# Transformer layer with two gated attention branches and product-key expert retrieval

A Trainium2 kernel in raw Bass, and a series of changes to it. Each change is traced through the code, then its result is given.

The kernel streams weight blocks of 2048 columns through two slots; ACT and Pool split the blocks into a high and a low part, except that the vector engine forms the low part of the first block, and the tensor engine forms three products per operand pair. After the two attention branches, the gated mix and the output projection, `h` holds the residual in SBUF. The expert part computes key scores, takes the top 16 per head on the vector engine, and runs 128 `down` tiles, which ACT copies out of PSUM, Pool scales by `rstd_h` and ACT passes through Gelu. Gate matrices are built from one-hot products and stored to DRAM, then multiplied into the Gelu results for the `up` blocks, which the vector engine adds to `h`. Buffers sit at fixed SBUF offsets and share bytes over time, and counting semaphores such as `quarters`, `down_out`, `pre_ready`, `sall` and `g_sb` order the engines.

## The inputs

The reference program's inputs, by name, type and shape:

~~~text
x: float32 [1, 512, 2048]
norm1_gain: float32 [1, 2048]
w_in: float32 [1, 2048, 8704]
b_gate: float32 [1, 4096]
q_norm_a: float32 [1, 64]
k_norm_a: float32 [1, 64]
attn_sinks: float32 [1, 16]
q_norm_b: float32 [1, 64]
k_norm_b: float32 [1, 64]
rel_bias: float32 [1, 16, 320]
w_branch_a: float32 [1, 1024, 2048]
w_branch_b: float32 [1, 1024, 2048]
w_out: float32 [1, 2048, 2048]
norm2_gain: float32 [1, 2048]
peer_w_query: float32 [1, 2048, 2048]
peer_sub_keys1: float32 [1, 8, 128, 128]
peer_sub_keys2: float32 [1, 8, 128, 128]
peer_down: float32 [1, 16384, 2048]
peer_up: float32 [1, 16384, 2048]
~~~

## The kernel

This version passes the check below. Parts that the changes do not touch are left out, as marked.

~~~python
import numpy as np
import concourse.bass as bass
from concourse import mybir
from contextlib import ExitStack
D = 2048
S = 512
P = 128
CT = D // P
TT = S // P
HD = 64
EPS = 1e-6
A_PAIRS = 8
B_PAIRS = 8
A_QW, A_KVW, B_W = 1024, 256, 1024
N_GATE = 2 * CT
HEADS = 8
TOPK = 16
KEYS = 128
EXPERT_TILES = 128
GROUPS = EXPERT_TILES // 4
B_PRE = 0
B_ATT_A = 5
B_ATT_B = B_ATT_A + 4 * 7
B_EPI = B_ATT_B + 4 * 8
B_BRANCH = B_EPI + 3
B_OUT = B_BRANCH + 16
B_QUERY = B_OUT + 16
B_DOWN = B_QUERY + 16
B_UP = B_DOWN + EXPERT_TILES
N_BLOCKS = B_UP + 4 * GROUPS
DOWN_TOPK = 11
GATE_GROUPS = 16
GT = S // GATE_GROUPS
MAIN, AUX, SC, TR, YB = 0, 2, 3, 5, 7
F32, F32R, U32 = mybir.dt.float32, mybir.dt.float32r, mybir.dt.uint32
ACT = mybir.ActivationFunctionType
ALU = mybir.AluOpType
AX = mybir.AxisListType.X
C_G1, C_G2, C_BG, C_QA, C_KA, C_QB, C_KB, C_SINK, C_EPS, N_COLS = 0, 16, 32, 64, 65, 66, 67, 68, 84, 85
def need(eng, sem, value):
    if not (isinstance(value, int) and value <= 0):
        eng.wait_ge(sem, value)
def repeat(eng, n, body, first=0):
    body(first)
    if n - first == 2:
        body(first + 1)
    elif n - first > 2:
        with eng.Fori(first + 1, n) as i:
            body(i)
def build(nc, x_t, w_stream, small, keys_t, rel_ext, consts, out):
    ctx = ExitStack()
    with ctx:
        sem = lambda name: ctx.enter_context(nc.semaphore(name))
        K = 1024
        BASE = 16512
        def at(name, kb, cols, dt=F32):
            return nc.alloc_sbuf_tensor_at(name, [P, cols], dt, offset=BASE + int(kb * K))
        raw = [at(f"w_raw{s}", 8 * s, 2048) for s in range(2)]
        whi = [at(f"w_hi{s}", 16 + 8 * s, 2048, F32R) for s in range(2)]
        wlo = [at(f"w_lo{s}", 32 + 8 * s, 2048, F32R) for s in range(2)]
        cst = at("cst", 48, 4 * 128)
        ident, head_ones, rot_t, ones = (cst[:, 128 * k:128 * k + 128] for k in range(4))
        mask_a = at("mask_a", 51, 256)
        iota = at("iota", 52, 128)
        cols = at("cols", 52.5, N_COLS)
        qscaled = at("qscaled", 52.875, 2)
        xn_hi, xn_lo = at("xn_hi", 53, CT * S, F32R), at("xn_lo", 85, CT * S, F32R)
        y_hi, y_lo = at("y_hi", 53, CT * S, F32R), at("y_lo", 85, CT * S, F32R)
        h = at("h", 53, CT * S)
        s_all = at("s_all", 149, TT * 16 * KEYS)
        gate_buf = at("gate_buf", 149, KEYS * GT)
        oh2 = [at(f"oh2_{s}", 165 + 2 * s, 512, F32R) for s in range(2)]
        oh1 = at("oh1", 169, 512)
        g_oh = [at(f"g_oh_{s}", 171 + 4 * s, 1024, F32R) for s in range(2)]
        g_first = at("g_first", 196, 512)
        g_part = [at(f"g_part{s}", kb, 512) for s, kb in enumerate((179, 205))]
        act_hi = [at(f"act_hi{s}", 149 + 8 * s, 4 * S, F32R) for s in range(2)]
        act_lo = [at(f"act_lo{s}", 165 + 8 * s, 4 * S, F32R) for s in range(2)]
        x_raw = at("x_raw", 117, CT * S)
        y_all = at("y_all", 117, CT * S)
        mix_hi, mix_lo = at("mix_hi", 117, CT * S, F32R), at("mix_lo", 149, CT * S, F32R)
        hn_hi, hn_lo = at("hn_hi", 85, CT * S, F32R), at("hn_lo", 117, CT * S, F32R)
        q_st, k_st, q_at, k_at = (at(n, 149 + 2 * k, S) for k, n in enumerate(["q_st", "k_st", "q_at", "k_at"]))
        v_raw, v_st, v_at = (at(n, 157 + 2 * k, S) for k, n in enumerate(["v_raw", "v_st", "v_at"]))
        g_raw = [at(f"g_raw{s}", 163 + 2 * s, S) for s in range(3)]
        sq, var, rst, newt = (at(n, 169 + 2 * k, S) for k, n in enumerate(["sq", "var", "rst", "newt"]))
        cos, sin = at("cos", 177, S), at("sin", 179, S)
        ka = [at(f"ka{g}", 181 + 2 * g, S) for g in range(2)]
        va = [at(f"va{g}", 185 + 2 * g, S) for g in range(2)]
        bias = [at(f"bias{s}", 189 + 2 * s, S) for s in range(2)]
        sc = [at(f"scores{s}", 193 + 2 * s, S) for s in range(2)]
        pt = [at(f"probs_t{s}", 197 + 2 * s, S) for s in range(2)]
        rope_t = at("rope_t", 201, S)
        x_sq = [at(f"x_sq{s}", 193 + 2 * s, S) for s in range(4)]
        eps_x, rstd_x = at("eps_x", 203, S), at("rstd_x", 205, S)
        mx, negm, psm, esk, rcp = (at(n, 207 + k / 32, 2) for k, n in enumerate(["mx", "negm", "psm", "esk", "rcp"]))
        g_in = [at(f"g_in{s}", 181 + 4 * s, 2 * S) for s in range(4)]
        m1 = [at(f"m1_{s}", 197 + 2 * s, S) for s in range(2)]
        m2 = [at(f"m2_{s}", 201 + 2 * s, S) for s in range(2)]
        ss2, sq2, diag = (at(n, 181 + 2 * k, S) for k, n in enumerate(["ss2", "sq2", "diag"]))
        mean2, root2, newt2 = (at(n, 203 + k / 32, TT) for k, n in enumerate(["mean2", "root2", "newt2"]))
        keys = at("keys", 191, 16 * KEYS)
        q_sb = [at(f"q_sb{s}", 199 + 2 * s, S) for s in range(2)]
        rstd_h = at("rstd_h", 50, S)
        gel_all = at("gel_all", 181, 4 * S)
        gel = [gel_all[:, S * s:S * (s + 1)] for s in range(4)]
        tk_in, tk_m, cand, cand_m, eq, prod = (
            at(n, 189 + k, 256) for k, n in enumerate(["tk_in", "tk_m", "cand", "cand_m", "eq", "prod"]))
        tk_v, tk_i = at("tk_v", 195, 32), at("tk_i", 195.125, 32, U32)
        tk_if, top_v = at("tk_if", 195.25, 32), at("top_v", 195.375, 16)
        top_p, top_a, top_b = (at(n, 195.5 + k / 16, 16, U32) for k, n in enumerate(["top_p", "top_a", "top_b"]))
        top_f = at("top_f", 195.75, 32)
        i1_all, i2_all, tv_all = (at(n, 196 + 2 * k, S) for k, n in enumerate(["i1_all", "i2_all", "tv_all"]))
        tv_sum, tv_rec = at("tv_sum", 202, 32), at("tv_rec", 202.25, 32)
        i1_t, i2_t = at("i1_t", 189, S), at("i2_t", 191, S)
        gt_hi, gt_lo = at("gt_hi", 193, S), at("gt_lo", 203, S)
        gel_in = [at("gel_in0", 189, 4 * S), at("gel_in1", 117, 4 * S)]
        g_exp = [at("g_exp0", 197, 4 * S), at("g_exp1", 125, 4 * S)]
        ps = ctx.enter_context(nc.psum_tensor("ps", [P, 8, 512], F32))
        bias_skew = nc.dram_tensor("bias_skew", [16, P * 640], F32).ap()
        gate_dram = nc.dram_tensor("gate_dram", [N_GATE, P, S], F32).ap()
        gel_dram = nc.dram_tensor("gel_dram", [GROUPS, P, 4 * S], F32).ap()
        g_dram = nc.dram_tensor("g_dram", [GATE_GROUPS, P, KEYS * GT], F32).ap()
# ... lines 124 to 149 left out
        hhi_ready, hlo_ready, rstd_h_ready = sem("h_hi_ready"), sem("h_lo_ready"), sem("h_rstd_ready")
        down_out, pre_ready = sem("down_out_of_psum"), sem("down_scaled")
        keys_in, qsb_ready, ks_mm, sall = sem("keys_in"), sem("query_sb"), sem("key_scores_mm"), sem("key_scores")
        gel_done, gel_out = sem("gelu_done"), sem("gelu_stored")
# ... lines 154 to 160 left out
        def raw_count(base, j, i, per=4):
            return 16 * ((base + j) // 2 + 1) + 8 * per * i
        def skewed(head):
            return bias_skew[head, 127:127 + P * 639].rearrange("(p c) -> p c", c=639)[:, 0:512]
        @block.sync
        def _(sp):
            def load_x(k):
                sp.dma_start(x_raw[:, 2048 * k:2048 * (k + 1)], x_t[:, 2048 * k:2048 * (k + 1)]).then_inc(s_x[k], 16)
# ... lines 169 to 174 left out
            def load(i):
                for s in range(2):
                    need(sp, hi_ready, 2 * i + s - 1)
                    need(sp, lo_ready, 2 * i + s - 1)
                    src = w_stream[2 * i + s] if isinstance(i, int) else w_stream[bass.ds(2 * i + s, 1)].rearrange("a p c -> (a p) c")
                    sp.dma_start(raw[s][:, :], src).then_inc(raw_in[s], 16)
# ... lines 181 to 186 left out
        def _(pool):
            def split(i):
                for s in range(1 if isinstance(i, int) and i == 0 else 0, 2):
                    pool.wait_ge(hi_ready, 2 * i + s + 1)
                    nc.gpsimd.tensor_tensor(wlo[s][:, :], raw[s][:, :], whi[s][:, :].bitcast(F32),
                                            ALU.subtract).then_inc(lo_ready, 1)
            def low(b, s):
                pool.wait_ge(hi_ready, b + 1)
                nc.gpsimd.tensor_tensor(wlo[s][:, :], raw[s][:, :], whi[s][:, :].bitcast(F32),
                                        ALU.subtract).then_inc(lo_ready, 1)
            def scale_down(i):
                for e in range(4):
                    t = 4 * i + e
                    low(B_DOWN + t + 1, (e + 1) % 2)
                    pool.wait_ge(down_out, t + 1)
                    nc.gpsimd.tensor_tensor(gel[e], gel[e], rstd_h[:, :], ALU.mult).then_inc(pre_ready, 1)
            pool.wait_ge(lo_ready, 1)
            split(0)
# ... lines 205 to 213 left out
        def _(act):
            def hi(base, j, i=0, per=4):
                s = (base + j) % 2
                b = base + j + per * i
                act.wait_ge(raw_in[s], raw_count(base, j, i, per))
                need(act, quarters, 4 * (b - 1))
                nc.scalar.activation(whi[s][:, :], raw[s][:, :], ACT.Copy).then_inc(hi_ready, 1)
            def take(b, s, dst):
                act.wait_ge(quarters, 4 * b + 4)
                nc.scalar.activation(dst, ps[:, MAIN + s, :], ACT.Copy).then_inc(tile_out, 1)
            def square(b, src):
                act.wait_ge(tile_out, b + 1)
                nc.scalar.activation(sq[:, :], src, ACT.Square).then_inc(sq_ready, 1)
            def rsqrt_guess(t):
                act.wait_ge(mean_ready, t + 1)
                nc.scalar.activation(rst[:, :], var[:, :], ACT.Ln)
                act.drain()
                nc.scalar.activation(rst[:, :], rst[:, :], ACT.Exp, scale=-0.5).then_inc(var_ready, 1)
            def take_v(t, dst):
                act.wait_ge(vt_ready, t + 1)
                nc.scalar.activation(dst, ps[:, AUX, :], ACT.Copy).then_inc(v_sb, 1)
            def take_gate(b, s, slot, gi, stored):
                need(act, g_out[slot], 16 * stored)
                take(b, s, g_raw[slot][:, :])
                act.wait_ge(tile_out, b + 1)
                dst = gate_dram[gi] if isinstance(gi, int) else gate_dram[bass.ds(gi, 1)].rearrange("a p c -> (a p) c")
                act.dma_start(dst, g_raw[slot][:, :]).then_inc(g_out[slot], 16)
            def keys_of(kind, s):
                return min(s % 4 + 1, 2 if kind == "A" else 4)
# ... lines 243 to 259 left out
            def load_bias(head, slot):
                act.dma_start(bias[slot][:, :], skewed(head)).then_inc(bias_in[slot], 16)
# ... lines 262 to 289 left out
            act.dma_start(bias_skew.rearrange("h (p c) -> h p c", c=640),
                          rel_ext[:, :].rearrange("h (o c) -> h o c", o=1).to_broadcast([16, P, 640])).then_inc(s_ext, 16)
            square(0, k_st[:, :])
            rsqrt_guess(0)
# ... lines 294 to 399 left out
            def branches(i):
                act.wait_ge(ylo_ready, CT)
                need(act, mix_done, 4 * i)
                for f in range(4):
                    act.dma_start(g_in[f][:, :].rearrange("p (g t) -> p g t", g=2),
                                  gate_dram[bass.ds(8 * i + 2 * f, 2)].rearrange("g p t -> p g t")).then_inc(gin[f], 16)
                for f in range(4):
                    hi(B_BRANCH, f + 2, i)
# ... lines 408 to 419 left out
            def queries(i):
                for f in range(4):
                    t = 4 * i + f
                    act.wait_ge(quarters, 4 * (B_QUERY + t) + 4)
                    need(act, ks_mm, t - 1)
                    nc.scalar.activation(q_sb[f % 2][:, :], ps[:, MAIN + f % 2, :], ACT.Copy).then_inc(qsb_ready, 1)
                    hi(B_QUERY, f + 2, i)
                    if isinstance(t, int) and t == 0:
# ... lines 428 to 430 left out
            repeat(act, 4, queries)
            def gelus(i, extra=None):
                for e in range(4):
                    t = 4 * i + e
                    if extra:
                        extra(2 * e)
                        extra(2 * e + 1)
                    act.wait_ge(quarters, 4 * (B_DOWN + t) + 4)
                    if e == 0:
                        need(act, gel_out, 16 * i)
                    nc.scalar.activation(gel[e], ps[:, MAIN + e % 2, :], ACT.Copy).then_inc(down_out, 1)
                    hi(B_DOWN, e + 2, i)
                    act.wait_ge(pre_ready, t + 1)
                    nc.scalar.activation(gel[e], gel[e], ACT.Gelu).then_inc(gel_done, 1)
                act.wait_ge(gel_done, 4 * i + 4)
# ... lines 446 to 454 left out
            def store_gates(g):
                act.wait_ge(g_sb, 8 * g + 8)
                dst = g_dram[g] if isinstance(g, int) else g_dram[bass.ds(g, 1)].rearrange("a p c -> (a p) c")
                act.dma_start(dst, gate_buf[:, :]).then_inc(g_dma, 16)
            def gelus_and_gates(i):
                g = i - DOWN_TOPK
# ... lines 461 to 474 left out
            def load_group(g, s):
                dst = gel_dram[g] if isinstance(g, int) else gel_dram[bass.ds(g, 1)].rearrange("a p c -> (a p) c")
                act.dma_start(gel_in[s][:, :], dst).then_inc(up_in[s], 16)
                act.dma_start(g_exp[s][:, :].rearrange("p (g c) -> p g c", g=GATE_GROUPS),
                              g_view[:, :, bass.ds(g, 1), :].rearrange("p g k c -> p (g k) c")).then_inc(up_in[s], 16)
            def act_high(n, s, e):
                act.wait_ge(a_mul, n + 1)
                nc.scalar.activation(act_hi[s][:, S * e:S * (e + 1)], gel_in[s][:, S * e:S * (e + 1)],
                                     ACT.Copy).then_inc(a_hi, 1)
            act.wait_ge(g_dma, 16 * GATE_GROUPS)
            act.wait_ge(idx_ready, 2)
            load_group(0, 0)
# ... lines 487 to 511 left out
        def _(v):
            vec = nc.vector
            def newton(var_, rst_, newt_):
                vec.tensor_tensor(newt_[:, :], rst_[:, :], rst_[:, :], ALU.mult)
                v.drain()
                vec.tensor_tensor(newt_[:, :], newt_[:, :], var_[:, :], ALU.mult)
                v.drain()
                vec.tensor_scalar(newt_[:, :], newt_[:, :], -0.5, 1.5, ALU.mult, ALU.add)
                v.drain()
            def normed(t, dst, gain):
                v.wait_ge(var_ready, t + 1)
                newton(var, rst, newt)
                vec.scalar_tensor_tensor(out=dst, in0=dst, scalar=gain, in1=rst[:, :], op0=ALU.mult, op1=ALU.mult)
                v.drain()
                vec.tensor_tensor(dst, dst, newt[:, :], ALU.mult).then_inc(nrm_done, 1)
            def rope(t, src, dst):
                v.wait_ge(rot_ready, t + 1)
                vec.tensor_tensor(rope_t[:, :], ps[:, AUX, :], sin[:, :], ALU.mult)
                vec.tensor_tensor(dst, src, cos[:, :], ALU.mult)
                v.drain()
                vec.tensor_tensor(dst, dst, rope_t[:, :], ALU.add).then_inc(rope_done, 1)
            vec.memset(negm[:, :], 0.0).then_inc(warm, 1)
            v.wait_ge(hi_ready, 1)
            vec.tensor_tensor(wlo[0][:, :], raw[0][:, :], whi[0][:, :].bitcast(F32), ALU.subtract).then_inc(lo_ready, 1)
            v.wait_ge(s_cols, 16)
            for k in range(4):
# ... lines 538 to 544 left out
                for c in {0: range(4), 1: range(4, 8), 2: (), 3: range(8, CT)}[k]:
# ... lines 546 to 548 left out
                    else:
                        vec.tensor_tensor(sq[:, :], sq[:, :], x_sq[c % 4][:, :], ALU.add).then_inc(sq_acc, 1)
                    v.drain()
            v.wait_ge(s_const, 80)
            for k, c in enumerate((C_QA, C_QB)):
                vec.tensor_scalar(qscaled[:, k:k + 1], cols[:, c:c + 1], HD ** -0.5, None, ALU.mult).then_inc(qs_ready, 1)
            v.wait_ge(x_log, 1)
            vec.tensor_scalar(eps_x[:, :], ps[:, AUX, :], EPS / D, EPS * EPS, ALU.mult, ALU.add).then_inc(eps_ready, 1)
            v.drain()
            def first_rstd():
# ... lines 559 to 567 left out
            def mean_square(t):
                v.wait_ge(ss_ready, t + 1)
                vec.scalar_tensor_tensor(out=var[:, :], in0=ps[:, AUX, :], scalar=1.0 / HD, in1=eps_x[:, :],
                                         op0=ALU.mult, op1=ALU.add).then_inc(mean_ready, 1)
                v.drain()
            def scale_v(n, b):
                v.wait_ge(tile_out, b + 1)
                vec.tensor_tensor(v_raw[:, :], v_raw[:, :], rstd_x[:, :], ALU.mult).then_inc(v_scaled, 1)
# ... lines 576 to 589 left out
            def step(kind, k, a):
# ... lines 591 to 610 left out
                else:
                    vec.tensor_scalar(negm[:, r:r + 1], mx[:, r:r + 1], -1.0, None, ALU.mult).then_inc(s_sm, 1)
                v.wait_ge(s_exp, 8 * a + k + 1)
                if kind == "A":
# ... lines 615 to 617 left out
                v.drain()
                vec.tensor_scalar(sc[r][:, 0:n], sc[r][:, 0:n], rcp[:, r:r + 1], None, ALU.mult).then_inc(s_nrm, 1)
            def attended(a):
                v.wait_ge(s_pv, 8 * a + 8)
                vec.tensor_scalar(y_all[:, bass.ds(S * a, S)], ps[:, YB, :], 1.0, None, ALU.mult).then_inc(y_done, 1)
            def pair_a(i, n0):
                n, a = n0 + i, n0 - 1 + i
# ... lines 625 to 681 left out
            def branches(i):
# ... lines 683 to 693 left out
                for f in range(4):
# ... lines 695 to 706 left out
                    vec.tensor_tensor(mix_lo[:, bass.ds(S * t, S)], m1[r][:, :],
                                      mix_hi[:, bass.ds(S * t, S)].bitcast(F32), ALU.subtract).then_inc(mix_done, 1)
                v.drain()
            repeat(v, 4, branches)
            vec.memset(ss2[:, :], 0.0)
            v.wait_ge(xh_in, 16)
            def residual(t, f):
                v.wait_ge(quarters, 4 * (B_OUT + t) + 4)
                hf = h[:, bass.ds(S * t, S)]
                vec.tensor_tensor(hf, ps[:, MAIN + f % 2, :], hf, ALU.add).then_inc(h_done, 1)
                v.drain()
            def add_square(t):
                hf = h[:, bass.ds(S * t, S)]
                vec.tensor_tensor(sq2[:, :], hf, hf, ALU.mult)
                v.drain()
                vec.tensor_tensor(ss2[:, :], ss2[:, :], sq2[:, :], ALU.add).then_inc(ss2_done, 1)
                v.drain()
            def low_h(c):
                v.wait_ge(hhi_ready, c + 1)
                vec.scalar_tensor_tensor(out=hn_lo[:, S * c:S * (c + 1)], in0=h[:, S * c:S * (c + 1)],
                                         scalar=cols[:, C_G2 + c:C_G2 + c + 1],
                                         in1=hn_hi[:, S * c:S * (c + 1)].bitcast(F32),
                                         op0=ALU.mult, op1=ALU.subtract).then_inc(hlo_ready, 1)
# ... lines 730 to 743 left out
            v.wait_ge(y02, 1)
            vec.reciprocal(root2[:, :], root2[:, :])
            vec.tensor_scalar(mean2[:, :], ps[:, AUX, 0:TT], 1.0 / D, EPS, ALU.mult, ALU.add)
            v.drain()
            vec.tensor_tensor(newt2[:, :], mean2[:, :], root2[:, :], ALU.mult)
            v.drain()
            vec.scalar_tensor_tensor(out=newt2[:, :], in0=newt2[:, :], scalar=-0.5, in1=root2[:, :],
                                     op0=ALU.mult, op1=ALU.mult)
            v.drain()
            vec.scalar_tensor_tensor(out=root2[:, :], in0=newt2[:, :], scalar=1.5, in1=root2[:, :],
                                     op0=ALU.add, op1=ALU.mult)
            v.drain()
            vec.tensor_tensor(diag[:, :].rearrange("p (i c) -> p i c", i=TT),
                              ident.rearrange("p (o c) -> p o c", o=1).to_broadcast([P, TT, P]),
                              root2[:, :].rearrange("p (i o) -> p i o", o=1).to_broadcast([P, TT, P]),
                              ALU.mult).then_inc(diag_ready, 1)
            v.wait_ge(rstd2_mm, 1)
            vec.tensor_scalar(rstd_h[:, :], ps[:, YB, :], 1.0, None, ALU.mult).then_inc(rstd_h_ready, 1)
            s_view = s_all[:, :].rearrange("p (i c) -> p i c", i=TT)
            def queries(i):
                for f in range(4):
                    t = 4 * i + f
                    v.wait_ge(ks_mm, t + 1)
                    vec.tensor_tensor(s_view[:, :, bass.ds(KEYS * t, KEYS)],
                                      ps[:, SC + f % 2, :].rearrange("p (i c) -> p i c", i=TT),
                                      root2[:, :].rearrange("p (i o) -> p i o", o=1).to_broadcast([P, TT, KEYS]),
                                      ALU.mult).then_inc(sall, 1)
            repeat(v, 4, queries)
            v.drain()
            def top16(src, spare, vals, idx):
                for s_, sp_, v_, i_ in zip(src, spare, vals, idx):
                    vec.max(v_[:, 0:8], s_)
                v.drain()
                for s_, sp_, v_, i_ in zip(src, spare, vals, idx):
                    vec.max_index(i_[:, 0:8], v_[:, 0:8], s_)
                    vec.match_replace(sp_, v_[:, 0:8], s_, -3.0e38)
                v.drain()
                for s_, sp_, v_, i_ in zip(src, spare, vals, idx):
                    vec.max(v_[:, 8:16], sp_)
                v.drain()
                for s_, sp_, v_, i_ in zip(src, spare, vals, idx):
                    vec.max_index(i_[:, 8:16], v_[:, 8:16], sp_)
                v.drain()
            def spread(a, n):
                return a.rearrange("p (k o) -> p k o", o=1).to_broadcast([P, TOPK, n])
            def tiled(a, n):
                return a.rearrange("p (o k) -> p o k", o=1).to_broadcast([P, n, TOPK])
            grid = lambda t: t[:, :].rearrange("p (a b) -> p a b", a=TOPK)
            with v.Fori(0, TT * HEADS) as u:
                vec.tensor_scalar(tk_in[:, :], s_all[:, bass.ds(2 * KEYS * u, 2 * KEYS)], 1.0, None, ALU.mult)
                v.drain()
                top16([tk_in[:, 0:128], tk_in[:, 128:256]], [tk_m[:, 0:128], tk_m[:, 128:256]],
                      [tk_v[:, 0:16], tk_v[:, 16:32]], [tk_i[:, 0:16], tk_i[:, 16:32]])
                vec.tensor_copy(tk_if[:, :], tk_i[:, :])
                vec.tensor_tensor(grid(cand), spread(tk_v[:, 0:16], TOPK), tiled(tk_v[:, 16:32], TOPK), ALU.add)
                v.drain()
                top16([cand[:, :]], [cand_m[:, :]], [top_v[:, :]], [top_p[:, :]])
                vec.tensor_scalar(tv_all[:, bass.ds(TOPK * u, TOPK)], top_v[:, :], 1.0, None, ALU.mult)
                vec.tensor_single_scalar(top_a[:, :], top_p[:, :], 4, ALU.logical_shift_right)
                vec.tensor_single_scalar(top_b[:, :], top_p[:, :], 15, ALU.bitwise_and)
# ... lines 804 to 807 left out
                for half, dst in ((0, i1_all), (1, i2_all)):
# ... lines 809 to 812 left out
                    v.drain()
                    vec.reduce_sum(dst[:, bass.ds(TOPK * u, TOPK)], grid(prod), AX)
                v.drain()
            per_head = lambda t: t[:, :].rearrange("p (u k) -> p u k", k=TOPK)
            one_each = lambda t: t[:, :].rearrange("p (u o) -> p u o", o=1).to_broadcast([P, TT * HEADS, TOPK])
            vec.tensor_copy(tv_sum[:, :], per_head(tv_all)[:, :, 0])
            v.drain()
            vec.tensor_tensor(per_head(tv_all), per_head(tv_all), one_each(tv_sum), ALU.subtract).then_inc(tv_sub, 1)
            v.wait_ge(tv_exp, 1)
            vec.reduce_sum(tv_sum[:, :], per_head(tv_all), AX)
            v.drain()
            vec.reciprocal(tv_rec[:, :], tv_sum[:, :])
            v.drain()
            vec.tensor_tensor(per_head(tv_all), per_head(tv_all), one_each(tv_rec), ALU.mult).then_inc(tk_done, 1)
            v.wait_ge(tk_tr, 3)
            vec.tensor_copy(i1_t[:, :], ps[:, TR + 1, :])
            vec.tensor_copy(i2_t[:, :], ps[:, YB, :])
            v.wait_ge(gthi_ready, 1)
            vec.tensor_tensor(gt_lo[:, :], ps[:, TR, :], gt_hi[:, :], ALU.subtract).then_inc(idx_ready, 1)
            v.drain()
            quad = lambda t: t[:, :].rearrange("p (t k) -> p t k", t=4)
            def gates_out(g, q):
                v.wait_ge(gp_ready, 8 * g + q + 1)
                r = q % 2
                low_part = ps[:, SC + 2 * r:SC + 2 * r + 2, :].rearrange("p b (t h k) -> p h (b t) k", t=2, h=2)[:, 1]
                in_group = lambda q: gate_buf[:, :].rearrange("p (k t) -> p t k", t=GT)[:, 4 * q:4 * q + 4, :]
                if q == 1:
                    need(v, g_dma, 16 * g)
                    vec.tensor_copy(in_group(0), quad(g_first))
                vec.tensor_tensor(quad(g_first) if q == 0 else in_group(q), low_part, quad(g_part[r]),
                                  ALU.add).then_inc(g_sb, 1)
            def one_hots(g):
                for q in range(8):
                    n, r = 8 * g + q, q % 2
                    four = lambda t: t[:, bass.ds(4 * n, 4)].rearrange("p (t o) -> p t o", o=1).to_broadcast([P, 4, KEYS])
                    line = iota[:, :].rearrange("p (o k) -> p o k", o=1).to_broadcast([P, 4, KEYS])
                    need(v, g_mm, n - 1)
                    vec.tensor_tensor(quad(oh2[r]), line, four(i2_t), ALU.is_equal)
                    vec.tensor_tensor(quad(oh1), line, four(i1_t), ALU.is_equal)
                    v.drain()
                    both = g_oh[r][:, :].rearrange("p (t h k) -> p h t k", t=4, h=2)
                    vec.tensor_tensor(both[:, 0], quad(oh1), four(gt_hi), ALU.mult)
                    vec.tensor_tensor(both[:, 1], quad(oh1), four(gt_lo), ALU.mult).then_inc(oh_ready, 1)
                    if not (isinstance(g, int) and q < 2):
                        gates_out(g if q >= 2 else g - 1, (q - 2) % 8)
                    v.drain()
            repeat(v, GATE_GROUPS, one_hots)
            gates_out(GATE_GROUPS - 1, 6)
            gates_out(GATE_GROUPS - 1, 7)
            vec.memset(tv_sum[:, :], 0.0).then_inc(idx_ready, 1)
            def product(n, s, e):
                vec.tensor_tensor(gel_in[s][:, S * e:S * (e + 1)].rearrange("p (g t) -> p g t", g=GATE_GROUPS),
                                  gel_in[s][:, S * e:S * (e + 1)].rearrange("p (g t) -> p g t", g=GATE_GROUPS),
                                  g_exp[s][:, :].rearrange("p (g k t) -> p g k t", k=4, t=GT)[:, :, e, :],
                                  ALU.mult).then_inc(a_mul, 1)
            def low(n, s, e):
                v.wait_ge(a_hi, n + 1)
                vec.tensor_tensor(act_lo[s][:, S * e:S * (e + 1)], gel_in[s][:, S * e:S * (e + 1)],
                                  act_hi[s][:, S * e:S * (e + 1)].bitcast(F32), ALU.subtract).then_inc(a_lo, 1)
# ... lines 872 to 876 left out
            def up(i, last=False):
                for gg in range(2):
                    g = 2 * i + gg
                    for t in range(CT):
                        tile = CT * g + t
                        more = not (last and gg == 1)
                        if t == 0 and more:
                            v.wait_ge(up_in[1 - gg], 32 * i + 32 if gg == 0 else 32 * i + 64)
                            for e in range(4):
                                product(4 * g + 4 + e, 1 - gg, e)
                        v.wait_ge(quarters, 4 * B_UP + tile + 1)
                        ht = h[:, S * t:S * (t + 1)]
                        vec.tensor_tensor(ht, ps[:, (t + 2) % 8, :], ht, ALU.add).then_inc(acc_done, 1)
                        if t in (5, 7, 9, 11) and more:
                            low(4 * g + 4 + t // 2 - 2, 1 - gg, t // 2 - 2)
# ... lines 892 to 897 left out
        def _(pe):
            mm = nc.tensor.matmul
            def stream(b, s, tiles, extras=None, before=None):
                pe.wait_ge(lo_ready, b + 1)
                extras = extras or {}
                n = 0
                per = 16 // len(tiles)
                for k, (bank, free, rhs) in enumerate(tiles):
                    if free:
                        need(pe, *free)
                    for c in range(per):
                        if before and k == 0:
                            pe.wait_ge(*before(c))
                        w = slice(P * (per * k + c), P * (per * k + c + 1))
                        hi_, lo_ = rhs[c]
                        for lhs, r in ((whi[s], hi_), (whi[s], lo_), (wlo[s], hi_)):
                            m = mm(ps[:, bank, :], lhs[:, w], r, start=(n % (3 * per) == 0),
                                   stop=(n % (3 * per) == 3 * per - 1))
                            n += 1
                            if n % 12 == 0:
                                m.then_inc(quarters, 1)
                            for work in extras.get(n, ()):
                                work()
            def operand(hi_t, lo_t, c0=0, n=CT):
                return [(hi_t[:, S * c:S * (c + 1)], lo_t[:, S * c:S * (c + 1)]) for c in range(c0, c0 + n)]
            def sum_heads(t, waits=()):
                for w in waits:
                    need(pe, *w)
                pe.wait_ge(sq_ready, t + 1)
                mm(ps[:, AUX, :], head_ones, sq[:, :], start=True, stop=True).then_inc(ss_ready, 1)
            def rotate(t, norm, src):
                pe.wait_ge(nrm_done, norm + 1)
                mm(ps[:, AUX, :], rot_t, src, start=True, stop=True).then_inc(rot_ready, 1)
            def turn_v(t, waits=()):
                for w in waits:
                    need(pe, *w)
                pe.wait_ge(v_scaled, t + 1)
                for i in range(TT):
                    m = nc.tensor.transpose(ps[:, AUX, P * i:P * (i + 1)], v_raw[:, P * i:P * (i + 1)], ident)
                m.then_inc(vt_ready, 1)
            xn = operand(xn_hi, xn_lo)
            def proj(b, s, extras=None, before=None):
                stream(b, s, [(MAIN + s, (tile_out, b - 1), xn)], extras, before)
            def sum_features():
                pe.wait_ge(sq_acc, CT)
                mm(ps[:, AUX, :], ones, sq[:, :], start=True, stop=True).then_inc(ss_mm, 1)
# ... lines 944 to 952 left out
                def where(u):
                    hf, i = u // 4, u % 4
                    return hf, i, range(max(0, i - 1) if kind == "A" else 0, i + 1)
# ... lines 956 to 982 left out
            def with_steps(kind, G, a, blocks, extra, first, gap):
                plan = [dict() for _ in blocks]
                todo = [(first + gap * k, (lambda k=k: step(kind, G, k, a))) for k in range(10)] + list(extra)
                for pos, work in todo:
                    j = min((pos - 1) // 48, len(blocks) - 1)
                    plan[j].setdefault(pos - 48 * j, []).append(work)
                for (b, s), extras in zip(blocks, plan):
                    proj(b, s, extras)
            def pair_a(i, n0, G, more=()):
                n, a = n0 + i, n0 - 1 + i
                b = B_ATT_A + 4 * (n0 - 1) + 4 * i
                with_steps("A", G, a, [(b + j, (1 + j) % 2) for j in range(4)],
                           [(76, lambda: sum_heads(2 + n, [(v_sb, 2), (rope_done, 2 + n)])),
                            (130, lambda: rotate(2 + n, 2 + n, q_st[:, :])), *more], 12, 18)
# ... lines 997 to 1001 left out
            def pair_b(i, n0, kind):
                n, a = n0 + i, n0 - 1 + i
                b = B_ATT_B + 4 * (n0 - 8) + 4 * i
                t = 10 + 2 * (n - 8)
                free = [(rope_done, 10)] if kind == "A" else [(v_sb, 2 + n - 8)]
                with_steps(kind, 1, a, [(b + j, (1 + j) % 2) for j in range(4)],
                           [(76, lambda: sum_heads(t, free)),
                            (124, lambda: sum_heads(t + 1, [(var_ready, t + 1)])),
                            (168, lambda: turn_v(2 + n - 8, [(var_ready, t + 2)]))], 12, 18)
# ... lines 1011 to 1015 left out
            def branches(i):
                for jj in range(2):
                    for side, rhs in enumerate((ya, yb)):
                        stream(B_BRANCH + 4 * i + 2 * jj + side, side,
                               [(4 * jj + 2 * side + ff, (mix_done, 4 * i + 2 * jj - 2), rhs) for ff in range(2)],
                               before=(lambda c, side=side: (ylo_ready, 1 + 8 * side + c)) if jj == 0 else None)
            repeat(pe, 4, branches)
            mixed = operand(mix_hi, mix_lo)
            def project_out(i):
                pe.wait_ge(mix_done, CT - 2)
                for f in range(4):
                    t = 4 * i + f
                    stream(B_OUT + t, f % 2, [(MAIN + f % 2, (h_done, t - 1), mixed)],
                           before=(lambda c: (mix_done, c + 1)) if f == 0 else None)
            repeat(pe, 4, project_out)
            def sum_h():
                pe.wait_ge(ss2_done, CT)
                for i in range(TT):
                    m = mm(ps[:, AUX, i:i + 1], ss2[:, P * i:P * (i + 1)], ones[:, 0:1], start=True, stop=True)
                m.then_inc(ss2_mm, 1)
            def spread_rstd():
                pe.wait_ge(diag_ready, 1)
                mm(ps[:, YB, :], ones, diag[:, :], start=True, stop=True).then_inc(rstd2_mm, 1)
            hn = operand(hn_hi, hn_lo)
            pe.wait_ge(keys_in, 16)
            def key_scores(t, r):
                pe.wait_ge(qsb_ready, t + 1)
                need(pe, sall, t - 1)
                for i in range(TT):
                    m = mm(ps[:, SC + r, P * i:P * (i + 1)], q_sb[r][:, P * i:P * (i + 1)],
                           keys[:, bass.ds(KEYS * t, KEYS)], start=True, stop=True)
                m.then_inc(ks_mm, 1)
            def queries(i):
                for f in range(4):
                    t = 4 * i + f
                    before = (lambda c: (hlo_ready, c + 1)) if isinstance(t, int) and t == 0 else None
                    last = {} if isinstance(t, int) and t == 0 else {24: [lambda t=t, f=f: key_scores(t - 1, (f + 1) % 2)]}
                    if isinstance(t, int) and t == 1:
                        last = {12: [sum_h], 24: last[24], 40: [spread_rstd]}
                    stream(B_QUERY + t, f % 2, [(MAIN + f % 2, (qsb_ready, t - 1), hn)], last, before)
            repeat(pe, 4, queries)
            pe.wait_ge(qsb_ready, CT)
            key_scores(CT - 1, 1)
            def down(i, gates=None):
                for e in range(4):
                    t = 4 * i + e
                    extras = {}
                    if gates:
                        extras = {12: [lambda e=e: gates(2 * e)], 36: [lambda e=e: gates(2 * e + 1)]}
                    stream(B_DOWN + t, e % 2, [(MAIN + e % 2, (down_out, t - 1), hn)], extras)
            repeat(pe, DOWN_TOPK - 1, down)
            pe.wait_ge(tk_done, 1)
            for bank, src in ((TR, tv_all), (TR + 1, i1_all), (YB, i2_all)):
                for i in range(TT):
                    m = nc.tensor.transpose(ps[:, bank, P * i:P * (i + 1)], src[:, P * i:P * (i + 1)], ident)
                m.then_inc(tk_tr, 1)
            down(DOWN_TOPK - 1)
            def down_and_gates(i):
                g = i - DOWN_TOPK
                def gates(q):
                    n, r = 8 * g + q, q % 2
                    pe.wait_ge(oh_ready, n + 1)
                    need(pe, g_sb, n - 1)
                    for t in range(4):
                        both = slice(2 * KEYS * (t % 2), 2 * KEYS * (t % 2 + 1))
                        m = mm(ps[:, SC + 2 * r + t // 2, both], oh2[r][:, KEYS * t:KEYS * (t + 1)],
                               g_oh[r][:, 2 * KEYS * t:2 * KEYS * (t + 1)], start=True, stop=True)
                    m.then_inc(g_mm, 1)
                down(i, gates)
            repeat(pe, DOWN_TOPK + GATE_GROUPS, down_and_gates, DOWN_TOPK)
            with pe.Fori(DOWN_TOPK + GATE_GROUPS, GROUPS) as i:
                down(i)
            def up(i):
                for gg in range(2):
                    g = 2 * i + gg
                    rhs = operand(act_hi[gg], act_lo[gg], 0, 4)
                    pe.wait_ge(a_lo, 4 * g + 4)
                    for q in range(4):
                        if q == 1:
                            pe.wait_ge(down_out, EXPERT_TILES)
                        stream(B_UP + 4 * g + q, q % 2,
                               [((4 * q + d + 2) % 8, (acc_done, CT * g + 4 * q + d - 7), rhs) for d in range(4)])
            repeat(pe, GROUPS // 2, up)
_INS = ["x_t", "w_stream", "small", "keys_t", "rel_ext", "consts"]
def shape_constants():
    c = np.zeros((P, 1920), np.float32)
    p = np.arange(P)
    c[:, 0:128] = np.eye(P)
    c[:, 128:256] = (p[:, None] // HD == p[None, :] // HD)
    rot = HD // 4
    for base in (0, HD):
        for k in range(rot // 2):
            c[base + k + rot // 2, 256 + base + k] = -1.0
            c[base + k, 256 + base + k + rot // 2] = 1.0
    c[:, 384:512] = 1.0
    q, k = p[:, None] // HD, np.arange(256)[None, :] // HD
    c[:, 512:768] = np.where((k == q + 2) | (k == q + 1), 0.0, -1e30)
    c[:, 768:896] = p[None, :]
    inv = (np.float32(500000.0) ** (-np.arange(0, rot, 2, dtype=np.float32) / np.float32(rot))).astype(np.float32)
    ang = np.arange(S, dtype=np.float32)[None, :] * inv[:, None]
    c[:, 896:1408] = 1.0
    for base in (0, HD):
# ... lines 1118 to 1122 left out
def lay_out(a):
    x_t = a["x"][0].T.reshape(CT, P, S).transpose(1, 0, 2).reshape(P, CT * S)
    w = np.empty((N_BLOCKS, P, 2048), np.float32)
    def tiles(m):
        return m.reshape(CT, P, -1, P).transpose(2, 1, 0, 3).reshape(-1, P, 2048)
# ... lines 1128 to 1131 left out
    kb, vb, ga, gb = qb + 8, qb + 16, qb + 24, qb + 24 + CT
    gate = [(ga if g % 2 == 0 else gb) + g // 2 for g in range(N_GATE)]
    order = []
    for n in range(1, 8):
# ... lines 1136 to 1138 left out
    order = [ka, ka + 1, ("q", 0), va, va + 1] + order + gate[29:]
    for b, src in enumerate(order):
        w[b] = qa[src[1]] if isinstance(src, tuple) else w_in[src]
    wa = a["w_branch_a"][0].reshape(2, 2, 4, HD, D).transpose(0, 2, 1, 3, 4).reshape(A_QW, D)
    for side, m in enumerate((wa, a["w_branch_b"][0])):
        w[B_BRANCH + side:B_OUT:2] = m.reshape(8, P, 8, 2, P).transpose(2, 1, 3, 0, 4).reshape(8, P, 2048)
    w[B_OUT:B_QUERY] = tiles(a["w_out"][0])
    w[B_QUERY:B_DOWN] = tiles(a["peer_w_query"][0])
    w[B_DOWN:B_UP] = a["peer_down"][0].reshape(EXPERT_TILES, KEYS, CT, P).transpose(0, 3, 2, 1).reshape(-1, P, 2048)
    up = a["peer_up"][0].reshape(GROUPS, 4, KEYS, 4, 4, P)
# ... lines 1149 to 1162 left out
def kernel(**inputs):
# ... lines 1164 to 1167 left out
    args = [nc.dram_tensor(n, arrays[n].shape, F32, kind="ExternalInput").ap() for n in _INS]
    out = nc.dram_tensor("out", (P, CT * S), F32, kind="ExternalOutput").ap()
# ... lines 1170 to 1173 left out
~~~

## The check

Each version is built for the chip and then run in the instruction-level simulator with its race detector on. The run must end, and the outputs must be finite and agree with the reference within bounds. A version can fail by a data race (a PSUM bank conflict among them), a semaphore race, a deadlock, NaN or inf, wrong values, a read of memory that it has not written, or a refusal by the build. The simulator fills memory that was never written with NaN and refuses most reads of bytes that still belong to an earlier tile.

## Change 1, to the kernel above

~~~diff
--- before.py
+++ after.py
@@ -72,7 +72,6 @@
         oh2 = [at(f"oh2_{s}", 165 + 2 * s, 512, F32R) for s in range(2)]
         oh1 = at("oh1", 169, 512)
         g_oh = [at(f"g_oh_{s}", 171 + 4 * s, 1024, F32R) for s in range(2)]
-        g_first = at("g_first", 196, 512)
         g_part = [at(f"g_part{s}", kb, 512) for s, kb in enumerate((179, 205))]
         act_hi = [at(f"act_hi{s}", 149 + 8 * s, 4 * S, F32R) for s in range(2)]
         act_lo = [at(f"act_lo{s}", 165 + 8 * s, 4 * S, F32R) for s in range(2)]
@@ -98,7 +97,7 @@
         m1 = [at(f"m1_{s}", 197 + 2 * s, S) for s in range(2)]
         m2 = [at(f"m2_{s}", 201 + 2 * s, S) for s in range(2)]
         ss2, sq2, diag = (at(n, 181 + 2 * k, S) for k, n in enumerate(["ss2", "sq2", "diag"]))
-        mean2, root2, newt2 = (at(n, 203 + k / 32, TT) for k, n in enumerate(["mean2", "root2", "newt2"]))
+        mean2, root2, newt2 = (at(n, 187 + k / 32, TT) for k, n in enumerate(["mean2", "root2", "newt2"]))
         keys = at("keys", 191, 16 * KEYS)
         q_sb = [at(f"q_sb{s}", 199 + 2 * s, S) for s in range(2)]
         rstd_h = at("rstd_h", 50, S)
@@ -833,14 +832,12 @@
             quad = lambda t: t[:, :].rearrange("p (t k) -> p t k", t=4)
             def gates_out(g, q):
                 v.wait_ge(gp_ready, 8 * g + q + 1)
+                if q == 0:
+                    need(v, g_dma, 16 * g)
                 r = q % 2
                 low_part = ps[:, SC + 2 * r:SC + 2 * r + 2, :].rearrange("p b (t h k) -> p h (b t) k", t=2, h=2)[:, 1]
-                in_group = lambda q: gate_buf[:, :].rearrange("p (k t) -> p t k", t=GT)[:, 4 * q:4 * q + 4, :]
-                if q == 1:
-                    need(v, g_dma, 16 * g)
-                    vec.tensor_copy(in_group(0), quad(g_first))
-                vec.tensor_tensor(quad(g_first) if q == 0 else in_group(q), low_part, quad(g_part[r]),
-                                  ALU.add).then_inc(g_sb, 1)
+                vec.tensor_tensor(gate_buf[:, :].rearrange("p (k t) -> p t k", t=GT)[:, 4 * q:4 * q + 4, :],
+                                  low_part, quad(g_part[r]), ALU.add).then_inc(g_sb, 1)
             def one_hots(g):
                 for q in range(8):
                     n, r = 8 * g + q, q % 2
~~~

The change drops `g_first`, has `gates_out` write the q = 0 sum straight into `gate_buf` after a wait on `g_dma`, and moves `mean2`, `root2` and `newt2` from offset 203 to 187. Two things are to be checked: whether the `g_dma` wait at q = 0 can always be met, and whether every read of `root2` in `queries` is ordered before the first write of `gel[3]`.

`store_gates(g - 1)` asks for `g_sb` at 8g. The vector engine makes the last of those increments in `gates_out(g - 1, 7)`, at q = 1 of `one_hots(g)`, and the moved wait for 16g stands at q = 2. No store counted there waits on an increment behind the wait. What decides comes earlier, in the first pass of `gelus`.

`gel_all` covers 181 to 189 KB, so `gel[3]` begins at 187, and `root2`, at 187 + 1/32, lies in its columns 8 to 11. The vector engine reads `root2` in `queries` for t = 0 to 15. ACT first writes `gel[3]` at t = 3, behind `quarters` at 4 * (116 + 3) + 4 = 480. The `down` blocks that complete this count follow `key_scores(CT - 1, 1)`, where `need(pe, sall, t - 1)` asks for 14, which covers the reads t = 0 to 13. `down` then waits on `lo_ready` and `down_out`, raised by Pool and ACT, and ACT's waits on `pre_ready` lead back to Pool.

The read for t = 15, from bank `SC + 1`, is therefore unordered with ACT's Copy into `gel[3]`: a data race.

Verdict: it fails with a data race.

Result: the version failed with a data race.

~~~text
RaceCondition: Single-core race (core 0)
WRITE(gel_all_140) without proper synchronization with prior op READ(root2_134) which is DVE instruction #1236, but this WRITE is only synchronized with DVE instructions through #1234.
Prior Instruction I-3621 : DVE TensorTensor out=[dt.float32@s_all_65_set:R[DVE_tmp_3626][[8192, 128], [2048, 4], [1, 128]]] in=[dt.float32@ps_set+2048:[[4096, 128], [1, 512]], dt.float32@root2_134_set:[[4, 128], [1, 4], [0, 128]]] op=AluOpType.mult  update:S[key_scores]++1
Current Instruction I-1491 : ACT Activation wait:S[mm_quarters]>=480 out=[dt.float32@gel_all_140_set+1536:[[2048, 128], [1, 512]]] in=[dt.float32@ps_set+512:[[4096, 128], [1, 512]], 0, 1, 0] func=ActivationFunctionType.Copy  update:S[down_out_of_psum]++1
~~~

## Change 2, to the kernel above

~~~diff
--- before.py
+++ after.py
@@ -1092,7 +1092,7 @@
                     pe.wait_ge(a_lo, 4 * g + 4)
                     for q in range(4):
                         if q == 1:
-                            pe.wait_ge(down_out, EXPERT_TILES)
+                            pe.wait_ge(pre_ready, EXPERT_TILES)
                         stream(B_UP + 4 * g + q, q % 2,
                                [((4 * q + d + 2) % 8, (acc_done, CT * g + 4 * q + d - 7), rhs) for d in range(4)])
             repeat(pe, GROUPS // 2, up)
~~~

The change makes the tensor engine, before the second block of each group in `up`, wait for `pre_ready` instead of `down_out` to reach `EXPERT_TILES`. Two things are to be checked: whether `pre_ready` at that count implies that every copy out of the `MAIN` banks in `gelus` has finished, and whether `scale_down` can reach that count without work that `up` issues after the wait.

Block q = 1 of `up` writes banks (4 + d + 2) % 8, that is 6, 7, 0 and 1, and 0 and 1 are the `MAIN` pair. ACT's Copy of tile t in `gelus` raises `down_out`; the Trainium skill's page on PSUM states that an attached increment fires on completion. In `scale_down`, `pool.wait_ge(down_out, t + 1)` precedes the multiplication that raises `pre_ready`, one increment per tile. Count 128 includes tile 127, issued after `down_out` had reached 128, so every copy has finished.

For tile 127 Pool first runs `low(B_DOWN + t + 1, (e + 1) % 2)`, the split of block `B_UP`. Block q = 0, ahead of the wait, has already waited for `lo_ready` at `B_UP + 1`, so this split is complete. Next Pool needs ACT's Copy of tile 127, behind `quarters` at 4 * (116 + 127) + 4 = 976, which the last `down` block supplies. ACT's earlier wait for `pre_ready` at 127 is served by tile 126, ahead of that split on Pool.

The multiplication needs nothing more, and in later groups the count already stands at 128.

Verdict: it passes the check.

Result: the version passed the check.

## Change 3, to the kernel above

~~~diff
--- before.py
+++ after.py
@@ -1062,7 +1062,7 @@
                     extras = {}
                     if gates:
                         extras = {12: [lambda e=e: gates(2 * e)], 36: [lambda e=e: gates(2 * e + 1)]}
-                    stream(B_DOWN + t, e % 2, [(MAIN + e % 2, (down_out, t - 1), hn)], extras)
+                    stream(B_DOWN + t, e % 2, [(MAIN + e % 2, (pre_ready, t - 1), hn)], extras)
             repeat(pe, DOWN_TOPK - 1, down)
             pe.wait_ge(tk_done, 1)
             for bank, src in ((TR, tv_all), (TR + 1, i1_all), (YB, i2_all)):
~~~

The change makes each block in `down` wait for `pre_ready` instead of `down_out` to reach t - 1 before it writes its `MAIN` bank. Two things are to be checked: whether `scale_down` can raise `pre_ready` to t - 1 without anything that block t produces, and whether that count implies that the copy of tile t - 2 out of the same bank has finished.

In `stream`, `pe.wait_ge(lo_ready, b + 1)` stands ahead of `need(pe, *free)`. For block t its count is `B_DOWN` + t + 1, and the split that supplies it is the `low` call at the head of tile t - 1 in `scale_down`. On Pool's queue the multiplication of tile t - 2, which brings `pre_ready` to t - 1, stands ahead of that split, with its own wait on `down_out` already passed. When the tensor engine reaches the changed wait, that multiplication has been issued and lacks nothing from block t. For t = 0 and 1 the values are -1 and 0, and `need` emits no wait.

Block t writes `MAIN + e % 2` with t = 4i + e, so tile t - 2 used the bank before it. ACT's Copy of tile t - 2 brings `down_out` to t - 1. `pre_ready` rises once per tile, so a count of t - 1 includes a multiplication of tile t - 2 or later, and `pool.wait_ge(down_out, t + 1)` made that one wait for at least t - 1 copies. The bank has been read before block t writes it.

Verdict: it passes the check.

Result: the version passed the check.
